# A change to a kernel

A Trainium2 kernel in raw Bass. Each change is traced through the code before it is run; then its result is given, and at the end why.

## The inputs

From the reference program:

~~~python
D_MODEL = 1024
BATCH = 1
SEQ = 256
DEPTH = 1
EPS = 1e-6
ROPE_THETA = 500000.0
Q_BLOCK = 128
MLA_HEADS = 8
MLA_Q_LORA = 256
MLA_KV_LORA = 128
MLA_NOPE = 64
MLA_ROPE = 32
MLA_V = 64
DSA_HEADS = 8
DSA_HEAD_DIM = 64
DSA_ROT = DSA_HEAD_DIM // 4
IDX_HEADS = 8
IDX_DIM = 64
IDX_ROT = IDX_DIM // 4
TOPK_MAX = 256
N_EXPERTS = 32
TOP_K = 4
D_FF = 1024
SWIGLU_LIMIT = 7.0
SWIGLU_ALPHA = 1.702
EXPERT_BLOCK = 256
IN_SPLITS = (MLA_Q_LORA, MLA_KV_LORA, MLA_ROPE,
             DSA_HEADS * DSA_HEAD_DIM, DSA_HEAD_DIM, DSA_HEAD_DIM,
             IDX_HEADS * IDX_DIM, IDX_DIM, IDX_HEADS,
             D_MODEL, D_MODEL)
D_IN = 256 + 128 + 32 + 512 + 64 + 64 + 512 + 64 + 8 + D_MODEL + D_MODEL
kernel_name = 'hybrid_mla_dsa_gated_moe_block'
_drawn_inputs = setup_inputs
def setup_inputs(seed: int = 0) -> dict:
    key = jax.random.key(seed)
    ks = jax.random.split(key, 20)
    f32 = jnp.float32
    L = DEPTH
    def nrm(k, shape, scale):
        return jax.random.normal(k, shape, f32) * scale
    def gain(k, shape):
        return 1.0 + 0.1 * jax.random.normal(k, shape, f32)
    return {
        'x': nrm(ks[0], (BATCH, SEQ, D_MODEL), 1.0),
        'positions': jnp.tile(jnp.arange(SEQ, dtype=jnp.int32)[None, :], (BATCH, 1)),
        'attn_norm_g': gain(ks[1], (L, D_MODEL)),
        'w_in': nrm(ks[2], (L, D_MODEL, D_IN), D_MODEL ** -0.5),
        'mla_q_norm_g': gain(ks[3], (L, MLA_Q_LORA)),
        'mla_w_uq': nrm(ks[4], (L, MLA_Q_LORA, MLA_HEADS * (MLA_NOPE + MLA_ROPE)), MLA_Q_LORA ** -0.5),
        'mla_kv_norm_g': gain(ks[5], (L, MLA_KV_LORA)),
        'mla_w_ukv': nrm(ks[6], (L, MLA_KV_LORA, MLA_HEADS * (MLA_NOPE + MLA_V)), MLA_KV_LORA ** -0.5),
        'w_branch_mla': nrm(ks[7], (L, MLA_HEADS * MLA_V, D_MODEL), (MLA_HEADS * MLA_V) ** -0.5),
        'w_branch_dsa': nrm(ks[8], (L, DSA_HEADS * DSA_HEAD_DIM, D_MODEL), (DSA_HEADS * DSA_HEAD_DIM) ** -0.5),
        'w_out': nrm(ks[9], (L, D_MODEL, D_MODEL), D_MODEL ** -0.5),
        'ffn_norm_g': gain(ks[10], (L, D_MODEL)),
        'router_w': nrm(ks[11], (L, D_MODEL, N_EXPERTS), D_MODEL ** -0.5),
        'router_b': nrm(ks[12], (L, N_EXPERTS), 0.01),
        'w_gate_up': nrm(ks[13], (L, N_EXPERTS, D_MODEL, 2 * D_FF), D_MODEL ** -0.5),
        'b_gate_up': nrm(ks[14], (L, N_EXPERTS, 2 * D_FF), 0.02),
        'w_down': nrm(ks[15], (L, N_EXPERTS, D_FF, D_MODEL), D_FF ** -0.5),
        'b_down': nrm(ks[16], (L, N_EXPERTS, D_MODEL), 0.02),
        'final_norm_g': gain(ks[17], (D_MODEL,)),
    }
def setup_inputs(seed=0):
    import zlib
    import numpy as np
    out = dict(_drawn_inputs(seed))
    spreads = {}
    factors = {'b_gate_up': 5.161, 'b_down': 5.973}
    for name, (base, spread) in spreads.items():
        noise = np.random.default_rng([zlib.crc32(name.encode()), seed]).standard_normal(out[name].shape)
        drawn = base * np.exp(spread * noise) if base else spread * noise
        out[name] = __import__('jax').numpy.asarray(drawn.astype(out[name].dtype))
    for name, factor in factors.items():
        out[name] = (out[name] * factor).astype(out[name].dtype)
    return out
~~~

## The kernel

This version passes the check below. Parts that the changes do not touch are left out, as marked.

~~~python
from contextlib import ExitStack
import numpy as np
import concourse.bass as bass
from concourse import mybir
ALU = mybir.AluOpType
ACT = mybir.ActivationFunctionType
AXX = mybir.AxisListType.X
F32 = mybir.dt.float32
F32R = mybir.dt.float32r
I32 = mybir.dt.int32
P = 128
TOKENS, D = 256, 1024
TT = TOKENS // P
EPS = 1e-6
# ... lines 15 to 20 stand in the diff
HD, ROT = 64, 16
TOPK = min(256, TOKENS // 4)
GATES_AT = Q_LORA + KV_LORA + ROPE + 2 * HEADS * HD + 3 * HD + HEADS
D_IN = GATES_AT + 2 * D
# ... lines 25 to 28 left out
EXPERTS, EXP_K, FF = 32, 4, 1024
LIMIT, ALPHA = 7.0, 1.702
SLOTS = 64
CHUNKS = TOKENS // SLOTS
TABLE = EXPERTS * (CHUNKS + 1)
KC = D // P
BLK = 512
UNIT = KC * BLK
HALF = BLK // 2
RING = 6
FRONT_UNITS = 13
GU_UNITS, DN_UNITS = 4, 2
UNITS = GU_UNITS + DN_UNITS
SLOTS_W = 2 * UNITS
PARTS = {7: 2, 8: 2, 9: 4, 10: 2, 11: 4}
ORDER = (6, 7, 1, 8, 2, 3, 4, 9, 10, 5, 0, 11)
Z_UNITS = [[(C_QI, 512)], [(C_KB, 128), (C_KI, HD + HEADS)], [(C_QB, 512)], [(0, C_QB)]]
BATCHES = [(0, (0, 1, 2, 3)), (0, (4, 5, 6, 7)),
# ... lines 47 to 53 stand in the diff
CONST = {"ident": P, "ones": P, "slot": P, "before": P, "causal": P, "invfreq": ROPE // 2}
CONST_AT = {}
for _name, _n in CONST.items():
    CONST_AT[_name] = sum(CONST[k] for k in CONST_AT)
KEPT = CONST_AT["before"]
def constants():
    r = np.arange(P)
    part = {
        "ident": np.eye(P),
        "before": (r[:, None] < r[None, :]),
        "ones": np.ones((P, P)),
        "slot": np.broadcast_to(r[None, :] % SLOTS, (P, P)),
# ... lines 66 to 70 left out
def build(nc, x, positions, attn_norm_g, w_in, mla_q_norm_g, mla_w_uq, mla_kv_norm_g, mla_w_ukv,
# ... lines 72 to 75 left out
    with ctx:
        def sb(name, shape, dt=F32, scope=ctx):
            return scope.enter_context(nc.sbuf_tensor(name, shape, dt))
        def sem(name):
            return ctx.enter_context(nc.semaphore(name))
        cst = sb("cst", [P, KEPT])
        xs = sb("x_res", [P, TT, D])
        bias_gu = sb("bias_gu", [P, EXPERTS, 16])
        stat = sb("stat", [P, 16])
        posc = sb("posc", [P, TT, TABLE])
        gates = sb("gates", [P, TT, TABLE])
        n_items = sb("n_items", [P, 2], I32)
        g_tok = sb("g_tok", [P, 2, 4])
        def fb(name, shape, dt=F32):
            return sb(name, shape, dt, front)
# ... lines 91 to 111 left out
        pick = fb("pick", [P, 3, TOKENS])
        allow = fb("allow", [P, TT, TOKENS])
# ... lines 114 to 117 left out
        mlaT = fb("mlaT", [P, 4, TOKENS])
        dsaT = fb("dsaT", [P, 4, TOKENS])
        sgT = fb("sgT", [P, KC, 2, TOKENS])
        hT = fb("hT", [P, KC, TOKENS])
        x1T = fb("x1T", [P, KC, TOKENS])
        x1T_flat = x1T[:, :, :].rearrange("p c t -> p (c t)")
        bgu = x1T_flat[0:EXPERTS, :]
        qmT = x1T_flat[0:QK, :].rearrange("p (h t) -> p h t", h=HEADS)
        bd = fb("bd", [P, D])
        sq = fb("sq", [P, D])
        rstd_row = sq[:, BLK:BLK + TOKENS]
# ... lines 129 to 135 stand in the diff
        g_q = fb("g_q", [P, 2])
        g_kv = fb("g_kv", [P, 1])
        pos_i = fb("pos_i", [P, TT], I32)
        pos_f = fb("pos_f", [P, TT])
# ... lines 140 to 144 left out
        top8 = fb("top8", [P, TT, 8])
# ... lines 146 to 148 left out
        rw = fb("rw", [P, KC, EXPERTS])
        rb = fb("rb", [P, EXPERTS])
# ... lines 151 to 161 left out
        final_g = raw[:, ORDER[0], 0:D]
        B = [ctx.enter_context(nc.psum_tensor(f"bank{i}", [P, BLK], F32)) for i in range(8)]
        ZB, TB, SB, VB = B[0:2], B[2:4], B[4:6], B[6:8]
        TURN = TB + SB
        IDX_BANKS = (SB, TB, SB)
        ACC, GU, PREP, DN = B[0:4], B[4:6], B[6], B[7]
        def const(name, rows=P):
            a = CONST_AT[name]
            if a < KEPT:
                return cst[0:rows, a:a + CONST[name]]
            return cst2[0:rows, a - KEPT:a - KEPT + CONST[name]]
        ident = const("ident")
        x_in = [sem(f"x_in{t}") for t in range(TT)]
        cst_in = sem("cst_in")
        cst2_in = sem("cst2_in")
# ... lines 177 to 183 stand in the diff
        raw_in = [sem(f"raw_in{i}") for i in range(SLOTS_W)]
        out_done = sem("out_done")
        act_step = sem("act_step")
        dve_step = sem("dve_step")
# ... lines 188 to 243 left out
        wo_ps = sem("wo_ps")
        x1_ok = sem("x1_ok")
        f_sq = sem("f_sq")
        f_ms = sem("f_ms")
        f_rt = sem("f_rt")
        x1T_ps = sem("x1T_ps")
        x1T_ok = sem("x1T_ok")
        x1T_last = sem("x1T_last")
        rw_ok = sem("rw_ok")
        lg_ps = sem("lg_ps")
        lg_mx = sem("lg_mx")
        lg_ex = sem("lg_ex")
        sel_ok = sem("sel_ok")
# ... lines 257 to 262 stand in the diff
        hot_ok = sem("hot_ok")
        gated_ok = sem("gated_ok")
        gath_ps = sem("gath_ps")
        gath_ev = sem("gath_ev")
# ... lines 267 to 306 left out
        U_UP, U_G, U_BR, U_WO = 4, 5, 9, 11
# ... lines 308 to 346 left out
            def step(ins):
                n[0] += 1
                ins.then_inc(signal, 1)
                eng.wait_ge(signal, n[0])
# ... lines 351 to 353 left out
        def _(sp):
            sp.dma_start(cst[:, :], consts[:, 0:KEPT]).then_inc(cst_in, 16)
            sp.dma_start(xs[:, 0, :], x[0, 0:P, :]).then_inc(x_in[0], 16)
            def load_front(n):
# ... lines 358 to 360 left out
                if n == 0:
                    c0, w = Z_UNITS[0][0]
                    for k, landed in enumerate((z_half, done)):
                        cs = slice(4 * k, 4 * k + 4)
                        sp.dma_start(unit3(0, w)[:, cs, :], w_in_v[:, cs, c0:c0 + w]).then_inc(landed, 16)
                elif n == 1:
                    at = 0
                    for c0, w in Z_UNITS[1]:
                        sp.dma_start(unit3(1, 200)[:, :, at:at + w], w_in_v[:, :, c0:c0 + w]).then_inc(done, 16)
                        at += w
                elif n < 4:
                    c0, w = Z_UNITS[n][0]
                    sp.dma_start(unit3(n, w), w_in_v[:, :, c0:c0 + w]).then_inc(done, 16)
# ... lines 374 to 376 left out
                elif n < U_BR:
                    c0 = GATES_AT + (n - U_G) * BLK
                    sp.dma_start(unit3(n), w_in_v[:, :, c0:c0 + BLK]).then_inc(done, 16)
                elif n < U_WO:
                    sp.dma_start(br_w[n - U_BR], w_br_v[n - U_BR]).then_inc(done, 16)
                else:
                    c0 = (n - U_WO) * BLK
                    sp.dma_start(unit3(n), w_out_v[:, :, c0:c0 + BLK]).then_inc(done, 16)
# ... lines 385 to 388 left out
            load_front(0)
            sp.dma_start(xs[:, 1, :], x[0, P:2 * P, :]).then_inc(x_in[1], 16)
            load_front(1)
# ... lines 392 to 399 stand in the diff
            sp.dma_start(g_tok[:, :, :], ffn_norm_g[0].rearrange("(h p c) -> p h c", h=2, c=4)).then_inc(bd_in, 16)
            for q in range(4):
                sp.dma_start(bd[q * EXPERTS:(q + 1) * EXPERTS, :], b_down[0]).then_inc(bd_in, 16)
# ... lines 403 to 409 left out
            used_up(sp, 7)
            load_gate_up(0, 2, ORDER[2])
            sp.wait_ge(s_mx, 12)
# ... lines 413 to 418 stand in the diff
            load_gate_up(1, 2, ORDER[6])
            load_gate_up(1, 3, ORDER[7])
            sp.wait_ge(br_ok, 2 * KC)
# ... lines 422 to 426 left out
            sp.wait_ge(lg_ps, 2)
            load_gate_up(2, 1, ORDER[11])
            def load_round(j, last):
                even = sp.snap((2 * j) % EXPERTS)
                odd = sp.snap((2 * j + 1) % EXPERTS)
                even_last = sp.snap((2 * j + (EXPERTS - 1)) % EXPERTS)
                even_next = sp.snap((2 * j + 2) % EXPERTS)
# ... lines 434 to 436 left out
                def load_parts(k, src):
                    sp.wait_ge(used, SLOTS_W * j + (k + 1 - SLOTS_W))
                    n = PARTS.get(k, 1)
                    for c in range(n):
                        at = slice(c * UNIT // n, (c + 1) * UNIT // n)
                        done = part_in[k][c] if c < n - 1 else raw_in[ORDER[k]]
                        sp.dma_start(raw[:, ORDER[k], at], src(at)).then_inc(done, 16)
# ... lines 444 to 471 left out
            sp.dma_start(out[0, 0:P, 0:BLK], xs[:, 0, 0:BLK]).then_inc(out_done, 16)
# ... lines 473 to 476 left out
        def _(pe):
            def gemm(o, lhs, rhs, n, start=True):
                for c in range(n):
                    mm = pe.matmul(o, lhs(c), rhs(c), start=start and c == 0, stop=c == n - 1)
                return mm
            def turned(o, src):
                return pe.transpose(o, src, ident)
# ... lines 484 to 489 left out
            def turn_x(t):
                pe.wait_ge(x_in[t], 16)
                for c in range(KC):
                    tr = turned(B[2 + 2 * t + c // 4][:, (c % 4) * P:(c % 4 + 1) * P], xs[:, t, c:D:KC])
# ... lines 494 to 642 left out
            def turn_probs(b):
# ... lines 644 to 646 left out
                for m in range(4):
                    at = (m % 2) * 2 + m // 2 if b >= 8 else m
                    tr = turned(TB[b % 2][:, at * P:(at + 1) * P], prob[:, b % 2, m * P:(m + 1) * P])
                tr.then_inc(pT_ps, 1)
            def values(b):
                t, heads = BATCHES[b]
                pe.wait_ge(pT_ok, b + 1)
                for kt in range(t + 1):
                    for n, h in enumerate(heads):
                        m = n * (t + 1) + kt
                        half = V_DIM * (h % 2)
                        mm = pe.matmul(VB[t][half:half + V_DIM, (h // 2) * P:(h // 2 + 1) * P], v_ml[:, kt, h, :],
                                       probT[:, b % 2, m * P:(m + 1) * P], start=kt == 0, stop=kt == t)
                mm.then_inc(pv_ps, 1)
            def pair_values(b):
# ... lines 662 to 665 left out
                at = (heads[0] // 2) * P
                for kt in range(t + 1):
                    for k in range(2):
                        mm = pe.matmul(VB[t][V_DIM * k:V_DIM * (k + 1), at:at + n], z_kv[:, kt, HD:2 * HD],
                                       probT[:, (b + k) % 2, kt * n:(kt + 1) * n], start=kt == 0, stop=kt == t)
                        if kt == t:
                            mm.then_inc(pv_ps, 1)
# ... lines 673 to 687 left out
            def branch(i, mc):
                o = (mlaT, dsaT)[i]
                return gemm(SB[mc % 2][:, i * TOKENS:(i + 1) * TOKENS],
# ... lines 691 to 699 left out
            for mc in range(KC):
                if mc >= 2:
                    pe.wait_ge(br_ok, 2 * (mc - 1) - 1)
                    branch(0, mc)
                branch(1, mc).then_inc(br_ps, 1)
            landed_front(pe, U_WO)
# ... lines 706 to 756 stand in the diff
                        mm = pe.matmul(PREP[half * SLOTS:(half + 1) * SLOTS, :], onehot[:, t, :],
                                       xs[:, t, half * BLK:(half + 1) * BLK], start=t == 0, stop=t == TT - 1)
                mm.then_inc(gath_ps, 1)
            def turn_tokens(i):
                pe.wait_ge(gath_ev, i + 1)
                for c in range(4):
                    tr = turned(PREP[:, c * P:(c + 1) * P], ev[:, c:BLK:4])
                tr.then_inc(xT_ps, 1)
# ... lines 765 to 770 stand in the diff
            pairs = pe.value_load(n_items[0:1, 1:2], min_val=EXPERTS // 2 - 2, max_val=EXPERTS * CHUNKS // 2 - 2) + 2
            def turn_scatter(i):
                pe.wait_ge(gated_ok, i + 1)
                for t in range(TT):
                    tr = turned(PREP[:, t * P:(t + 1) * P], gated[:, t, :])
                tr.then_inc(sc_ps, 1)
            def scatter(i):
                pe.wait_ge(sc_ok, i + 1)
                pe.wait_ge(dn_ev, i + 1)
                for t in range(TT):
                    for half in range(2):
                        rows = slice(half * SLOTS, (half + 1) * SLOTS)
                        mm = pe.matmul(ACC[2 * t + half][:, :], scat[rows, t * P:(t + 1) * P], ev[rows, :],
                                       start=False, stop=True, skip_group_check=True)
                    mm.then_inc(scat_ps, 1)
            def start_sums():
                pe.wait_ge(gT_ok, 1)
                pe.wait_ge(bd_in, 16 * 5)
                for t in range(TT):
                    for n in range(2):
                        rows = slice((2 * t + n) * EXPERTS, (2 * t + n + 1) * EXPERTS)
                        mm = pe.matmul(ACC[2 * t + n][:, :], gateT[rows, t * P:(t + 1) * P], bd[rows, n * BLK:(n + 1) * BLK],
                                       start=True, stop=True)
                mm.then_inc(sums_ok, 1)
            def gate_up(j, odd, u, parted=False):
# ... lines 796 to 803 left out
                last = u == GU_UNITS - 1
                for k in range(2):
                    b, c = u // 2, 2 * (u % 2) + k
                    for pair in range(2):
                        if parted:
                            landed_part(pe, j, place, 2 * k + pair)
                        for half in range(2):
                            at = k * 2 * FF + pair * FF + half * BLK
                            mm = pe.matmul(GU[pair][half * SLOTS:(half + 1) * SLOTS, :], xT[:, c, b, :],
                                           w[:, at:at + BLK], start=u == 0 and k == 0, stop=last and k == 1)
                        if last and k == 1 and pair == 0:
                            mm.then_inc(glu_ps, 1)
                mm.then_inc(used, 1)
            def down(j, odd, u, parted=False, chunks=range(4)):
# ... lines 818 to 823 left out
                for c in chunks:
                    if parted:
                        landed_part(pe, j, place, c)
                    for half in range(2):
                        at = c * D + half * BLK
                        mm = pe.matmul(DN[half * SLOTS:(half + 1) * SLOTS, :], actT[:, c, u, :], w[:, at:at + BLK],
# ... lines 830 to 832 left out
            def last_down(j, u, chunks):
# ... lines 834 to 837 left out
                for c in chunks:
                    landed_part(pe, j, place, c)
                    for q, bank in enumerate(GU):
                        for half in range(2):
                            at = c * D + half * BLK + q * HALF
                            mm = pe.matmul(bank[half * SLOTS:(half + 1) * SLOTS, 0:HALF], xT[:, c, u, :], w[:, at:at + HALF],
# ... lines 844 to 921 left out
        def _(act):
# ... lines 923 to 979 left out
            act.copy(stat[:, 6:7], stat[:, 10:11]).then_inc(c_sq, 1)
            act.wait_ge(c_ms, 1)
            act.activation(stat[:, 7:11], stat[:, 7:11], ACT.Sqrt).then_inc(c_rt, 1)
# ... lines 983 to 986 left out
            for t in range(TT):
                act.wait_ge(up_ps, 2 * t + 1)
                q_flat = q_ml[:, t, :, :].rearrange("p h d -> p (h d)")
                act.activation(q_flat[:, 0:BLK], SB[0][:, :], ACT.Copy, scale=stat[:, 11 + t:12 + t]).then_inc(up_a, 1)
                act.activation(q_flat[:, BLK:768], SB[1][:, 0:256], ACT.Copy, scale=stat[:, 11 + t:12 + t]).then_inc(up_a, 1)
                act.wait_ge(up_ps, 2 * t + 2)
                for j in range(2):
                    src = VB[j][:, :].rearrange("p (h d) -> p h d", h=4)
                    act.activation(k_ml[:, t, 4 * j:4 * j + 4, 0:NOPE], src[:, :, 0:NOPE], ACT.Copy,
                                   scale=stat[:, 13 + t:14 + t]).then_inc(up_a, 1)
            gate_evac()
            for j in range(4):
                act.wait_ge(mT_ps, 2 * j + 1)
                act.copy(qmT[:, 2 * j:2 * j + 2, :].rearrange("p h t -> p (h t)"), TURN[2 * j % 4][0:QK, :]).then_inc(mq_ok, 1)
# ... lines 1001 to 1009 left out
            def out_of(b):
                if b % 6 in (1, 5):
# ... lines 1012 to 1014 left out
                    act.copy(to[:, :, t * P:(t + 1) * P], VB[t][:, :].rearrange("p (j q) -> p j q", j=4)).then_inc(pv_ok, 1)
            exps(0)
            for b in range(12):
# ... lines 1018 to 1024 left out
                    gate_evac()
                act.wait_ge(pT_ps, b + 1)
                act.copy(probT[:, b % 2, :], TB[b % 2][:, :]).then_inc(pT_ok, 1)
            out_of(11)
# ... lines 1029 to 1058 stand in the diff
                act.wait_ge(sc_ps, i + 1)
                act.copy(scat, PREP[:, 0:TOKENS]).then_inc(sc_ok, 1)
            def glu_out(i):
                act.wait_ge(glu_ps, i + 1)
                if not isinstance(i, int) or i > 0:
                    act.wait_ge(act_ok, i)
                act.copy(ev_gu[:, 0, :], GU[0][:, :]).then_inc(glu_ev, 1)
            def sigmoid(i):
                act.wait_ge(glu_ok, i + 1)
                act.activation(sig, glu, ACT.Sigmoid, scale=ALPHA).then_inc(sig2_ok, 1)
            def down_out(down_done):
                act.wait_ge(used, down_done)
                act.copy(ev[:, :], DN[:, :]).then_inc(dn_ev, 1)
# ... lines 1072 to 1092 left out
            act.copy(ev[:, 0:HALF], GU[0][:, 0:HALF]).then_inc(dn_ev, 1)
            act.wait_ge(used, UNITS * items)
            act.copy(ev[:, HALF:BLK], GU[1][:, 0:HALF]).then_inc(dn_ev, 1)
            def squared(t, n):
                act.activation(raw[:, ORDER[10 + n], t * BLK:(t + 1) * BLK], ACC[2 * t + n][:, :], ACT.Square,
                               scale=D ** -0.5, accum_out=stat[:, 7 + 2 * t + n:8 + 2 * t + n]).then_inc(y_sq, 1)
            def y_root(t):
                act.wait_ge(y_half, t + 1)
                act.wait_ge(y_sq, 2 * t + 2)
                act.activation(stat[:, 4 + t:5 + t], stat[:, 8 + 2 * t:9 + 2 * t], ACT.Sqrt,
                               bias=stat[:, 2 + t:3 + t]).then_inc(y_rt, 1)
            def scaled(t, n):
                at = slice(n * BLK, (n + 1) * BLK)
                act.wait_ge(fin_r, t + 1)
                act.wait_ge(yg_ok, 2 * t + 2)
                act.activation(xs[:, t, at], xs[:, t, at], ACT.Copy, scale=stat[:, t:t + 1]).then_inc(o_act, 1)
# ... lines 1109 to 1119 left out
            for n in range(2):
                at = slice(n * BLK, (n + 1) * BLK)
# ... lines 1122 to 1124 left out
        def _(dve):
# ... lines 1126 to 1139 left out
            dve.memset(stat[:, 14:15], 1.0).then_inc(one_ok, 1)
            dve.wait_ge(g_in_in, 16)
            def hidden(t):
                for k in range(2):
                    dve.wait_ge(hT_ps, 2 * t + k + 1)
                    dve.tensor_tensor(hT[:, 4 * k:4 * k + 4, t * P:(t + 1) * P], B[2 + 2 * t + k][:, :].rearrange("p (c n) -> p c n", c=4),
                                      g_in[:, 4 * k:4 * k + 4].unsqueeze(2).to_broadcast([P, 4, P]), ALU.mult).then_inc(hT_ok, 1)
            def x_rstd(t):
                dve.wait_ge(x_sq, t + 1)
                dve.tensor_scalar(stat[:, 2 + t:3 + t], stat[:, t:t + 1], 1.0 / D, EPS, ALU.mult, ALU.add).then_inc(x_ms, 1)
                dve.wait_ge(x_rt, t + 1)
                dve.reciprocal(stat[:, t:t + 1], stat[:, 4 + t:5 + t]).then_inc(x_rs, 1)
                dve.wait_ge(x_rs, t + 1)
                dve.tensor_scalar(diag[:, t, :], ident, stat[:, t:t + 1], None, ALU.mult).then_inc(diag_ok, 1)
# ... lines 1154 to 1159 left out
            for t in range(TT):
                dve.tensor_scalar(ang[:, 1, t, :], const("invfreq"), pos_f[:, t:t + 1], None, ALU.mult)
                last = dve.tensor_scalar(ang[:, 0, t, :], const("invfreq"), pos_f[:, t:t + 1], None, ALU.mult)
# ... lines 1163 to 1169 left out
            for _ in range(3):
                part = float((np.float32(rest).view(np.uint32) & np.uint32(0xFFFFF000)).view(np.float32))
                rest -= part
                step(dve.scalar_tensor_tensor(out=ang[:], in0=turns[:], scalar=-part, in1=ang[:], op0=ALU.mult, op1=ALU.add))
            step(dve.tensor_scalar(ang[:, 0], ang[:, 0], float(np.pi / 2), None, ALU.add))
# ... lines 1175 to 1178 left out
            dve.tensor_copy(rstd_row, B[6][:, 0:TOKENS]).then_inc(row_ok, 1)
# ... lines 1180 to 1183 left out
            step(rotate(z_kv[:, :, 2 * HD:3 * HD].unsqueeze(2)[:, :, :, 0:ROT], 1, ROT // 2, 2))
            step(dve.tensor_scalar(w_idx[:, :, :], z_kv[:, :, 3 * HD:3 * HD + HEADS], HEADS ** -0.5, None, ALU.mult))
            step(dve.tensor_copy(kk[:, :, :, :], z_kv[:, :, 2 * HD:3 * HD].unsqueeze(2).to_broadcast([P, TT, 2, HD])))
            rotate(z_qi[:, :, :].rearrange("p t (h d) -> p t h d", h=HEADS)[:, :, :, 0:ROT], HEADS, ROT // 2, 2).then_inc(qi_rot, 1)
# ... lines 1188 to 1195 stand in the diff
                dve.wait_ge(idx_rl, b + 1)
                for m, h in enumerate(heads):
                    src = prob[:, b % 2, m * w:(m + 1) * w]
                    if h == 0:
                        ins = dve.tensor_scalar(score[:, t, 0:w], src, w_idx[:, t, h:h + 1], None, ALU.mult)
                    else:
                        ins = dve.scalar_tensor_tensor(out=score[:, t, 0:w], in0=src, scalar=w_idx[:, t, h:h + 1],
                                                       in1=score[:, t, 0:w], op0=ALU.mult, op1=ALU.add)
# ... lines 1204 to 1207 left out
            for t in range(TT):
                last = dve.tensor_tensor(score[:, t, t * P:(t + 1) * P], score[:, t, t * P:(t + 1) * P], const("causal"), ALU.add)
            step(last)
            def topk():
                for t in range(TT):
# ... lines 1213 to 1221 left out
                    thr = top8[:, t, 7:8]
# ... lines 1223 to 1233 left out
            dve.tensor_scalar(stat[:, 9:11], stat[:, 9:11], 1.0 / KV_LORA, EPS, ALU.mult, ALU.add).then_inc(c_ms, 1)
            for c in range(2):
                dve.wait_ge(c_ps, 1)
                last = dve.tensor_scalar(c_qT[:, c, :], TB[0][:, c * TOKENS:(c + 1) * TOKENS], g_q[:, c:c + 1], None, ALU.mult)
            last.then_inc(c_ok, 1)
            dve.wait_ge(c_ps, 2)
            dve.tensor_scalar(c_kvT[:, :], TB[1][:, 0:TOKENS], g_kv[:, 0:1], None, ALU.mult).then_inc(c_ok, 1)
            dve.wait_ge(c_rt, 1)
            dve.reciprocal(stat[:, 11:15], stat[:, 7:11]).then_inc(c_rs, 1)
# ... lines 1243 to 1246 left out
            for t in range(TT):
                dve.wait_ge(up_ps, 2 * t + 2)
                dve.wait_ge(up_a, 4 * t + 4)
                for j in range(2):
                    src = VB[j][:, :].rearrange("p (h d) -> p h d", h=4)
                    dve.tensor_scalar(v_ml[:, t, 4 * j:4 * j + 4, :], src[:, :, NOPE:NOPE + V_DIM],
                                      stat[:, 13 + t:14 + t], None, ALU.mult).then_inc(up_d, 1)
# ... lines 1254 to 1257 left out
            def masked(b):
                t, heads = (BATCHES + PAIR_BATCHES)[b]
                w, n = P * (t + 1), len(heads)
                scale = (QK if b < 6 else HD) ** -0.5
# ... lines 1262 to 1277 left out
            def normalised(b):
# ... lines 1279 to 1282 left out
                step(dve.reciprocal(den[:, b % 2, 0:n], den[:, b % 2, 0:n]))
                dve.tensor_tensor(pr, pr, den[:, b % 2, 0:n].unsqueeze(2).to_broadcast([P, n, w]), ALU.mult).then_inc(p_ok, 1)
# ... lines 1285 to 1293 left out
            for mc in range(KC):
                dve.wait_ge(br_ps, mc + 1)
                dve.wait_ge(sig_ok, mc // 2 + 1)
                sg = sgT[:, mc, :, :].rearrange("p a t -> p (a t)")
# ... lines 1298 to 1354 stand in the diff
                                            stat[:, t:t + 1], ALU.is_equal, ALU.mult)
                hot.then_inc(hot_ok, 1)
            def weigh_tokens(i):
                for t in range(TT):
                    gd = dve.tensor_scalar(gated[:, t, :], const("slot"), posc[:, t, bass.ds(i, 1)],
# ... lines 1360 to 1366 stand in the diff
            step(dve.tensor_reduce(r_s[:, 0, 0:1], r_s[:, 0, 1:4], AXX, ALU.add))
            dve.tensor_scalar(n_items[:, 0:1], r_s[:, 0, 0:1], float(EXPERTS - 2), None, ALU.add)
            dve.tensor_scalar(n_items[:, 1:2], r_s[:, 0, 0:1], 0.5, float(EXPERTS // 2 - 2), ALU.mult, ALU.add).then_inc(n_ok, 1)
            dve.wait_ge(n_ok, 1)
            items = dve.value_load(n_items[0:1, 0:1], min_val=EXPERTS - 2, max_val=EXPERTS * CHUNKS - 2) + 2
# ... lines 1372 to 1374 left out
            def tokens_in(i):
                dve.wait_ge(xT_ps, i + 1)
                dve.tensor_tensor(xT[:, :, :, :], PREP[:, :].rearrange("p (c h s) -> p c h s", c=4, h=2),
                                  g_tok[:, :, :].rearrange("p h c -> p c h").unsqueeze(3).to_broadcast([P, 4, 2, SLOTS]),
                                  ALU.mult).then_inc(xT_ok, 1)
            def activate(i, last=False):
                e = i % EXPERTS if isinstance(i, int) else dve.snap(i % EXPERTS)
                def add_bias(pair):
                    dve.wait_ge(turn_ps, 2 * i + (pair + 1))
                    dve.tensor_tensor(gub[:, pair, :].rearrange("p (j s) -> p j s", s=SLOTS),
                                      GU[pair][:, :].rearrange("p (j s) -> p j s", s=SLOTS),
                                      bias_gu[:, bass.ds(e, 1), 8 * pair:8 * pair + 8].rearrange("p a j -> p (a j)")
                                      .unsqueeze(2).to_broadcast([P, 8, SLOTS]), ALU.add).then_inc(bias_ok, 1)
# ... lines 1388 to 1401 left out
                dve.scalar_tensor_tensor(out=lin, in0=lin, scalar=1.0, in1=glu, op0=ALU.add, op1=ALU.mult).then_inc(prod_ok, 1)
# ... lines 1403 to 1419 left out
            for t in range(TT):
                for n in range(2):
                    at = slice(n * BLK, (n + 1) * BLK)
# ... lines 1423 to 1522 left out
~~~

## The check

Each version is built for the chip and then run in the instruction-level simulator with its race detector on. The run must end, and the outputs must be finite and agree with the reference within bounds. A version can fail by a data race, a semaphore race, a deadlock, NaN or inf, wrong values, a read of memory that it has not written, or a refusal by the build. The simulator fills memory that was never written with NaN and refuses most reads of bytes that still belong to an earlier tile.

## Change 1, to the kernel above

~~~diff
--- before.py
+++ after.py
@@ -15,6 +15,7 @@
 THETA = 500000.0
 NEG = -1.0e30
 REMOVED = -3.0e38
+ABSENT = 3.0e38
 HEADS = 8
 Q_LORA, KV_LORA, NOPE, ROPE, V_DIM = 256, 128, 64, 32, 64
 QK = NOPE + ROPE
@@ -47,7 +48,7 @@
            (1, (0, 1)), (1, (2, 3)), (1, (4, 5)), (1, (6, 7))]
 PAIR_BATCHES = [(0, (0, 2, 4, 6)), (0, (1, 3, 5, 7)),
                 (1, (0, 2)), (1, (1, 3)), (1, (4, 6)), (1, (5, 7))]
-WARM = (4, 10, 6, 4)
+WARM = (2, 4, 3, 4)
 GATES_IDX = (2,)
 GATES_ATT = (0, 1, 2, 3, 4, 5, 6, 7, 8, 9, 10)
 GATES_FIRST = (6, 8, 10)
@@ -129,7 +130,9 @@
         z_kv = sq[:, 0:TT * 200].rearrange("p (t n) -> p t n", t=TT)
         gateT = fb("gateT", [P, BLK])
         cst2 = fb("cst2", [P, SLOTS + SLOTS + 2 * P])
-        lg, r_a, r_b, sel, gate, pm = (fb(f"route{k}", [P, TT, EXPERTS]) for k in range(6))
+        lg, r_a, r_b, gate, pm = (fb(f"route{k}", [P, TT, EXPERTS]) for k in range(5))
+        selx = fb("selx", [P, 1 + TT, EXPERTS])
+        sel = selx[:, 1:1 + TT, :]
         r_s = fb("r_s", [P, TT, 4])
         g_in = fb("g_in", [P, KC])
         g_ffn = fb("g_ffn", [P, KC])
@@ -177,7 +180,8 @@
         early_in = sem("early_in")
         g_in_in = sem("g_in_in")
         small_in = sem("small_in")
-        SMALL = 16 * 6
+        SMALL = 16 * 4
+        router_in = sem("router_in")
         bd_in = sem("bd_in")
         final_in = sem("final_in")
         part_in = {k: [sem(f"part_in{k}_{c}") for c in range(n - 1)] for k, n in PARTS.items()}
@@ -257,6 +261,8 @@
         gate_ok = sem("gate_ok")
         gates_ok = sem("gates_ok")
         pos_ps = sem("pos_ps")
+        tot_ps = sem("tot_ps")
+        zero_ok = sem("zero_ok")
         gT_ps = sem("gT_ps")
         gT_ok = sem("gT_ok")
         n_ok = sem("n_ok")
@@ -392,8 +398,6 @@
             sp.dma_start(bgu, b_gate_up[0]).then_inc(small_in, 16)
             sp.dma_start(g_q[:, :], mla_q_norm_g[0].rearrange("(p c) -> p c", c=2)).then_inc(small_in, 16)
             sp.dma_start(g_kv[:, :], mla_kv_norm_g[0].rearrange("(p c) -> p c", c=1)).then_inc(small_in, 16)
-            sp.dma_start(rw[:, :, :], router_w[0].rearrange("(p c) n -> p c n", c=KC)).then_inc(small_in, 16)
-            sp.dma_start(g_ffn[:, :], ffn_norm_g[0].rearrange("(p c) -> p c", c=KC)).then_inc(small_in, 16)
             sp.dma_start(rb[:, :], router_b[0].partition_broadcast(P)).then_inc(small_in, 16)
             load_front(2)
             load_front(3)
@@ -413,6 +417,8 @@
             load_gate_up(0, 3, ORDER[3])
             used_up(sp, 8)
             load_gate_up(1, 0, ORDER[4])
+            sp.dma_start(rw[:, :, :], router_w[0].rearrange("(c p) n -> p c n", p=P)).then_inc(router_in, 16)
+            sp.dma_start(g_ffn[:, :], ffn_norm_g[0].rearrange("(c p) -> p c", p=P)).then_inc(router_in, 16)
             used_up(sp, 9)
             load_gate_up(1, 1, ORDER[5])
             used_up(sp, 10)
@@ -706,51 +712,59 @@
             landed_front(pe, U_WO + 1)
             pe.wait_ge(g_ok, 16)
             pe.wait_ge(pT_ok, 12)
-            def project(t, n):
-                for c in range(KC):
+            def project(t, n, chunks=range(KC)):
+                for c in chunks:
                     if t == 0 and n == 0:
                         pe.wait_ge(br_ok, 2 * (c + 1))
                     mm = pe.matmul(B[2 * t + n][:, :], mT[:, c, t * P:(t + 1) * P], unit3(U_WO + n)[:, c, :],
                                    start=c == 0, stop=c == KC - 1)
-                mm.then_inc(wo_ps, 1)
-            def turn_x1(t):
-                pe.wait_ge(x1_ok, 2 * t + 2)
-                for c in range(KC):
-                    tr = turned(B[4 + 2 * t + c // 4][:, (c % 4) * P:(c % 4 + 1) * P], xs[:, t, c:D:KC])
-                    if c % 4 == 3:
-                        tr.then_inc(x1T_ps, 1)
-            def logits(t):
-                gemm(B[3 * t][:, 0:EXPERTS], lambda c: x1T[:, c, t * P:(t + 1) * P],
-                     lambda c: rw[:, c, :], KC).then_inc(lg_ps, 1)
+                if KC - 1 in chunks:
+                    mm.then_inc(wo_ps, 1)
+            def turn_x1(t, chunks, bank):
+                pe.wait_ge(x1_ok, 2 * t + chunks[0] // 4 + 1)
+                for k, c in enumerate(chunks):
+                    tr = turned(bank[:, k * P:(k + 1) * P], xs[:, t, c * P:(c + 1) * P])
+                tr.then_inc(x1T_ps, 1)
+            def logits(t, chunks=range(KC)):
+                for c in chunks:
+                    mm = pe.matmul(B[t][:, 0:EXPERTS], x1T[:, c, t * P:(t + 1) * P], rw[:, c, :], start=c == 0, stop=c == KC - 1)
+                if KC - 1 in chunks:
+                    mm.then_inc(lg_ps, 1)
             def stay_warm(n):
                 for _ in range(n):
-                    pe.matmul(B[1][:, 0:P], const("ones"), ident, start=True, stop=True)
+                    pe.matmul(B[2][:, 0:P], const("ones"), ident, start=True, stop=True)
             project(0, 0)
             project(0, 1)
-            project(1, 0)
-            turn_x1(0)
-            project(1, 1)
+            project(1, 0, range(4))
+            turn_x1(0, range(4), B[4])
+            turn_x1(0, range(4, 8), B[5])
+            project(1, 0, range(4, 8))
+            project(1, 1, range(4))
+            turn_x1(1, range(4), B[6])
             pe.wait_ge(x1T_ok, 2)
             pe.wait_ge(rw_ok, 1)
             logits(0)
+            project(1, 1, range(4, 8))
+            pe.wait_ge(x1T_ok, 3)
+            logits(1, range(4))
+            turn_x1(1, range(4, 6), B[7])
+            turn_x1(1, range(6, 8), B[5])
             stay_warm(WARM[0])
-            turn_x1(1)
-            pe.wait_ge(x1T_ok, 3)
             pe.wait_ge(x1T_last, 1)
-            logits(1)
+            logits(1, range(4, 6))
+            pe.wait_ge(x1T_ok, 4)
+            logits(1, range(6, 8))
             stay_warm(WARM[1])
-            pe.wait_ge(sel_ok, TT)
             ones, before = const("ones"), const("before")
             pe.wait_ge(cst2_in, 16)
-            pe.matmul(B[7][:, 0:32], before, sel[:, 0, :], start=True, stop=True)
-            pe.matmul(B[7][:, 32:64], ones, sel[:, 0, :], start=True, stop=False)
-            pe.matmul(B[7][:, 32:64], before, sel[:, 1, :], start=False, stop=True)
-            pe.matmul(B[7][:, 64:96], ones, sel[:, 0, :], start=True, stop=False)
-            pe.matmul(B[7][:, 64:96], ones, sel[:, 1, :], start=False, stop=True).then_inc(pos_ps, 1)
-            pe.wait_ge(gates_ok, 1)
+            pe.wait_ge(zero_ok, 1)
+            pe.wait_ge(sel_ok, TT)
+            pe.matmul(B[7][:, 0:64], ones, selx[:, 0:2, :].rearrange("p t e -> p (t e)"), start=True, stop=False)
+            pe.matmul(B[7][:, 0:64], before, selx[:, 1:3, :].rearrange("p t e -> p (t e)"), start=False, stop=True)\
+                .then_inc(pos_ps, 1)
             for t in range(TT):
-                tr = turned(B[2][:, t * P:(t + 1) * P], gates[:, t, 0:P])
-            tr.then_inc(gT_ps, 1)
+                mm = pe.matmul(B[4][:, 0:EXPERTS], ones, sel[:, t, :], start=t == 0, stop=t == TT - 1)
+            mm.then_inc(tot_ps, 1)
             def gather():
                 for t in range(TT):
                     for half in range(2):
@@ -765,6 +779,10 @@
             stay_warm(WARM[2])
             pe.wait_ge(hot_ok, 1)
             gather()
+            pe.wait_ge(gates_ok, 1)
+            for t in range(TT):
+                tr = turned(B[2][:, t * P:(t + 1) * P], gates[:, t, 0:P])
+            tr.then_inc(gT_ps, 1)
             turn_tokens(0)
             stay_warm(WARM[3])
             pe.wait_ge(n_ok, 1)
@@ -1029,30 +1047,36 @@
             for mc in range(0, KC, 2):
                 act.wait_ge(sg_ok, KC + mc + 2)
                 act.activation(sgT[:, mc:mc + 2, :, :], sgT[:, mc:mc + 2, :, :], ACT.Sigmoid).then_inc(sig_ok, 1)
-            def x1T_out(j):
-                t, a = j // 2, (j % 2) * 4
-                act.wait_ge(x1T_ps, j + 1)
-                act.copy(x1T[:, a:a + 4, t * P:(t + 1) * P], B[4 + j][:, :].rearrange("p (c t) -> p c t", c=4)).then_inc(x1T_ok, 1)
-            for t in range(TT):
-                act.wait_ge(x1_ok, 2 * t + 2)
-                step(act.activation(sq[:, :], xs[:, t, :], ACT.Square, accum_out=stat[:, t:t + 1]))
-                act.copy(stat[:, 6:7], stat[:, t:t + 1]).then_inc(f_sq, 1)
-                if t == 1:
-                    x1T_out(2)
+            def x1T_out(j, t, c0, n, bank):
+                act.wait_ge(x1T_ps, j)
+                act.copy(x1T[:, c0:c0 + n, t * P:(t + 1) * P], bank[:, 0:n * P].rearrange("p (c t) -> p c t", c=n)).then_inc(x1T_ok, 1)
+            def x1_root(t):
                 act.wait_ge(f_ms, t + 1)
                 act.activation(stat[:, 4 + t:5 + t], stat[:, 2 + t:3 + t], ACT.Sqrt).then_inc(f_rt, 1)
-                if t == 0:
-                    x1T_out(0)
-                    x1T_out(1)
+            def x1_square(t, n):
+                act.wait_ge(x1_ok, 2 * t + n + 1)
+                at = slice(n * BLK, (n + 1) * BLK)
+                act.activation(sq[:, at], xs[:, t, at], ACT.Square, scale=D ** -0.5,
+                               accum_out=stat[:, 7 + 2 * t + n:8 + 2 * t + n]).then_inc(f_sq, 1)
+            x1_square(0, 0)
+            x1_square(0, 1)
+            x1T_out(1, 0, 0, 4, B[4])
+            x1T_out(2, 0, 4, 4, B[5])
+            x1_root(0)
+            x1_square(1, 0)
+            x1T_out(3, 1, 0, 4, B[6])
+            x1_square(1, 1)
+            x1T_out(5, 1, 6, 2, B[5])
+            x1_root(1)
             for t in range(TT):
                 act.wait_ge(lg_mx, t + 1)
                 act.activation(r_b[:, t, :], lg[:, t, :], ACT.Exp, bias=r_s[:, t, 0:1]).then_inc(lg_ex, 1)
-            act.wait_ge(gT_ps, 1)
-            act.copy(gateT[:, 0:TOKENS], B[2][:, 0:TOKENS]).then_inc(gT_ok, 1)
             def tokens_out(i):
                 act.wait_ge(gath_ps, i + 1)
                 act.copy(ev[:, :], PREP[:, :]).then_inc(gath_ev, 1)
             tokens_out(0)
+            act.wait_ge(gT_ps, 1)
+            act.copy(gateT[:, 0:TOKENS], B[2][:, 0:TOKENS]).then_inc(gT_ok, 1)
             act.wait_ge(n_ok, 1)
             items = act.value_load(n_items[0:1, 0:1], min_val=EXPERTS - 2, max_val=EXPERTS * CHUNKS - 2) + 2
             def scatter_out(i):
@@ -1188,8 +1212,6 @@
             dve.wait_ge(bgu_ps, 1)
             dve.tensor_copy(bias_gu[:, :, :], B[7][:, :].rearrange("p (j e) -> p e j", e=EXPERTS)).then_inc(bgu_ok, 1)
             dve.wait_ge(small_in, SMALL)
-            dve.tensor_tensor(rw[:, :, :], rw[:, :, :], g_ffn[:, :].unsqueeze(2).to_broadcast([P, KC, EXPERTS]),
-                              ALU.mult).then_inc(rw_ok, 1)
             for b in range(6):
                 t, heads = PAIR_BATCHES[b]
                 w = P * (t + 1)
@@ -1298,57 +1320,49 @@
                 dve.tensor_tensor(sg, sg, SB[mc % 2][:, :], ALU.mult).then_inc(br_ok, 1)
                 dve.wait_ge(br_ok, 2 * mc + 1)
                 dve.tensor_tensor(mT[:, mc, :], sg[:, 0:TOKENS], sg[:, TOKENS:2 * TOKENS], ALU.add).then_inc(br_ok, 1)
-            def residual(t):
-                for n in range(2):
-                    dve.wait_ge(wo_ps, 2 * t + n + 1)
-                    at = slice(n * BLK, (n + 1) * BLK)
-                    dve.tensor_tensor(xs[:, t, at], xs[:, t, at], B[2 * t + n][:, :], ALU.add).then_inc(x1_ok, 1)
+            dve.wait_ge(router_in, 32)
+            dve.tensor_tensor(rw[:, :, :], rw[:, :, :], g_ffn[:, :].unsqueeze(2).to_broadcast([P, KC, EXPERTS]),
+                              ALU.mult).then_inc(rw_ok, 1)
+            dve.memset(selx[:, 0, :], 0.0).then_inc(zero_ok, 1)
+            def residual(t, n):
+                dve.wait_ge(wo_ps, 2 * t + n + 1)
+                at = slice(n * BLK, (n + 1) * BLK)
+                dve.tensor_tensor(xs[:, t, at], xs[:, t, at], B[2 * t + n][:, :], ALU.add).then_inc(x1_ok, 1)
             def mean(t):
-                dve.wait_ge(f_sq, t + 1)
-                dve.tensor_scalar(stat[:, 2 + t:3 + t], stat[:, t:t + 1], 1.0 / D, EPS, ALU.mult, ALU.add).then_inc(f_ms, 1)
+                dve.wait_ge(f_sq, 2 * t + 2)
+                dve.tensor_scalar(stat[:, 2 + t:3 + t], stat[:, 7 + 2 * t:8 + 2 * t], stat[:, 8 + 2 * t:9 + 2 * t], EPS,
+                                  ALU.add, ALU.add).then_inc(f_ms, 1)
             def root(t):
                 dve.wait_ge(f_rt, t + 1)
                 step(dve.reciprocal(stat[:, t:t + 1], stat[:, 4 + t:5 + t]))
             def route(t):
-                step(dve.scalar_tensor_tensor(out=lg[:, t, :], in0=B[3 * t][:, 0:EXPERTS],
+                dve.wait_ge(lg_ps, t + 1)
+                step(dve.scalar_tensor_tensor(out=lg[:, t, :], in0=B[t][:, 0:EXPERTS],
                                               scalar=stat[:, t:t + 1], in1=rb[:, :], op0=ALU.mult, op1=ALU.add))
                 step(dve.max(top8[:, t, :], lg[:, t, :]))
+                step(dve.memset(top8[:, t, EXP_K:8], ABSENT))
                 dve.tensor_scalar(r_s[:, t, 0:1], top8[:, t, 0:1], -1.0, None, ALU.mult).then_inc(lg_mx, 1)
-                thr = top8[:, t, EXP_K - 1:EXP_K]
-                dve.tensor_scalar(sel[:, t, :], lg[:, t, :], thr, 0.0, ALU.is_gt, ALU.add, accum_out=r_s[:, t, 1:2])
-                step(dve.tensor_scalar(r_a[:, t, :], lg[:, t, :], thr, None, ALU.is_equal))
-                dve.tensor_tensor_scan(pm[:, t, :], r_a[:, t, :], r_a[:, t, :], 0.0, ALU.add, ALU.max)
-                step(dve.tensor_scalar(r_s[:, t, 1:2], r_s[:, t, 1:2], -1.0, float(EXP_K), ALU.mult, ALU.add))
-                step(dve.scalar_tensor_tensor(out=r_a[:, t, :], in0=pm[:, t, :], scalar=r_s[:, t, 1:2], in1=r_a[:, t, :],
-                                              op0=ALU.is_le, op1=ALU.mult))
-                dve.tensor_tensor(sel[:, t, :], sel[:, t, :], r_a[:, t, :], ALU.add).then_inc(sel_ok, 1)
-            residual(0)
+                step(dve.match_replace(r_a[:, t, :], top8[:, t, :], lg[:, t, :], REMOVED))
+                dve.tensor_scalar(sel[:, t, :], r_a[:, t, :], REMOVED, None, ALU.is_equal).then_inc(sel_ok, 1)
+            residual(0, 0)
+            residual(0, 1)
             mean(0)
             root(0)
-            residual(1)
+            residual(1, 0)
+            route(0)
+            residual(1, 1)
             dve.wait_ge(x1T_ps, 4)
-            dve.tensor_copy(x1T[:, 4:8, P:2 * P], B[7][:, :].rearrange("p (c t) -> p c t", c=4)).then_inc(x1T_last, 1)
+            dve.tensor_copy(x1T[:, 4:6, P:2 * P], B[7][:, 0:2 * P].rearrange("p (c t) -> p c t", c=2)).then_inc(x1T_last, 1)
             mean(1)
-            dve.wait_ge(lg_ps, 1)
-            route(0)
             root(1)
-            dve.wait_ge(lg_ps, 2)
             route(1)
+            def positions_of(c):
+                return dve.tensor_scalar(posc[:, :, c * EXPERTS:(c + 1) * EXPERTS], pm[:, :, :], -1.0 - SLOTS * c, None, ALU.add)
             dve.wait_ge(sel_ok, TT)
-            dve.wait_ge(lg_ex, TT)
-            step(dve.tensor_tensor(r_b[:, :, :], r_b[:, :, :], sel[:, :, :], ALU.mult))
-            step(dve.tensor_reduce(r_s[:, :, 2:3], r_b[:, :, :], AXX, ALU.add))
-            step(dve.reciprocal(r_s[:, :, 3:4], r_s[:, :, 2:3]))
-            dve.tensor_tensor(gate[:, :, :], r_b[:, :, :], r_s[:, :, 3:4].to_broadcast([P, TT, EXPERTS]), ALU.mult).then_inc(gate_ok, 1)
-            dve.wait_ge(gate_ok, 1)
-            dve.tensor_copy(gates[:, :, :].rearrange("p t (c e) -> p t c e", e=EXPERTS),
-                            gate[:, :, :].unsqueeze(2).to_broadcast([P, TT, CHUNKS + 1, EXPERTS])).then_inc(gates_ok, 1)
             dve.wait_ge(pos_ps, 1)
             step(dve.scalar_tensor_tensor(out=pm[:, :, :], in0=B[7][:, 0:64].rearrange("p (t e) -> p t e", t=TT), scalar=1.0,
-                                          in1=sel[:, :, :], op0=ALU.add, op1=ALU.mult))
-            for c in range(CHUNKS + 1):
-                last = dve.tensor_scalar(posc[:, :, c * EXPERTS:(c + 1) * EXPERTS], pm[:, :, :], -1.0 - SLOTS * c, None, ALU.add)
-            step(last)
+                                          in1=sel, op0=ALU.add, op1=ALU.mult))
+            step(positions_of(0))
             def pick_tokens(i):
                 for t in range(TT):
                     hot = dve.tensor_scalar(onehot[:, t, :], const("slot")[:, 0:SLOTS], posc[:, t, bass.ds(i, 1)],
@@ -1360,7 +1374,20 @@
                                            gates[:, t, bass.ds(i, 1)], ALU.is_equal, ALU.mult)
                 gd.then_inc(gated_ok, 1)
             pick_tokens(0)
-            step(dve.tensor_reduce(r_s[:, 0, 0:1], B[7][:, 64:96], AXX, ALU.max))
+            dve.wait_ge(lg_ex, TT)
+            step(dve.tensor_tensor(r_b[:, :, :], r_b[:, :, :], sel, ALU.mult))
+            step(dve.tensor_reduce(r_s[:, :, 2:3], r_b[:, :, :], AXX, ALU.add))
+            step(dve.reciprocal(r_s[:, :, 3:4], r_s[:, :, 2:3]))
+            dve.tensor_tensor(gate[:, :, :], r_b[:, :, :], r_s[:, :, 3:4].to_broadcast([P, TT, EXPERTS]), ALU.mult).then_inc(gate_ok, 1)
+            dve.wait_ge(gate_ok, 1)
+            dve.tensor_copy(gates[:, :, :].rearrange("p t (c e) -> p t c e", e=EXPERTS),
+                            gate[:, :, :].unsqueeze(2).to_broadcast([P, TT, CHUNKS + 1, EXPERTS])).then_inc(gates_ok, 1)
+            dve.wait_ge(gates_ok, 1)
+            for c in range(1, CHUNKS + 1):
+                last = positions_of(c)
+            step(last)
+            dve.wait_ge(tot_ps, 1)
+            step(dve.tensor_reduce(r_s[:, 0, 0:1], B[4][:, 0:EXPERTS], AXX, ALU.max))
             for c in range(1, CHUNKS):
                 last = dve.tensor_scalar(r_s[:, 0, c:c + 1], r_s[:, 0, 0:1], float(SLOTS * c), float(EXPERTS), ALU.is_gt, ALU.mult)
             step(last)
~~~

### Trace

1. Hunks in order.
 - Constants: `ABSENT = 3.0e38`; `WARM` becomes (2, 4, 3, 4).
 - Buffers: `sel` becomes a view of `selx` [P, 3, 32], plane 0 extra.
 - Semaphores: `SMALL` 6 to 4 loads, new `router_in`, `tot_ps`, `zero_ok`.
 - SP: `rw` and `g_ffn` move later, with layout `(c p)`.
 - PE: `project`, `turn_x1` and `logits` are chunked. Logits use B[0], B[1]; turns use B[4], B[5], B[6], B[7], B[5]; `stay_warm` moves from B[1] to B[2]. Positions go to B[7], totals to B[4], and the gate transposes into B[2] move after `gather()`.
 - - ACT: half-row squares, four of the five turn groups, and the `gateT` copy moves after `tokens_out(0)`.
 - DVE: `rw` scaling moves, `residual` is split, `route` uses `match_replace`, and the gate work moves behind `pick_tokens(0)`.

2. Loads. `small_in` is raised by `bgu`, `g_q`, `g_kv` and `rb`: 4 × 16 = 64 = `SMALL`. `router_in` gets 2 × 16 = 32, and DVE waits 32, the full total, before scaling `rw`. Row d of `router_w` goes to partition d % 128, chunk d // 128. `turn_x1` turns `xs[:, t, c * P:(c + 1) * P]`, the same split, and `g_ffn` follows it. The three layouts agree.

3. Do the chunked turns and counts match? PE raises `x1T_ps` as 1 (t0, 0-3, B[4]), 2 (t0, 4-7, B[5]), 3 (t1, 0-3, B[6]), 4 (t1, 4-5, B[7]), 5 (t1, 6-7, B[5]). ACT waits 1, 2, 3, 5 with matching banks and chunks; DVE waits 4 and copies B[7][:, 0:256]. `x1_ok` thresholds are `2 * t + chunks[0] // 4 + 1`: 1, 2, 3, 4, 4, in DVE's residual order. B[5] is rewritten only after `x1T_ok` 3, past the second ACT copy. `logits(1)` waits 3, then `x1T_last`, then `x1T_ok` 4 for chunks 6-7. These agree.

4. Is there a cycle? DVE `root(0)` needs `f_rt` 1. ACT reaches it after turns 1 and 2, which need only `x1_ok` 2, already raised. `route(0)` needs `lg_ps` 1, and `logits(0)` needs `x1_ok` 3 (given by `residual(1, 0)` just before), `x1T_ok` 2 and `rw_ok`. `residual(1, 1)` needs `wo_ps` 4, raised by PE after logits 0 with no further DVE wait. `mean(1)` needs `f_sq` 4; ACT's `x1_square(1, 1)` needs `x1_ok` 4. `root(1)` needs ACT past turn 5, available from PE after `x1_ok` 4. The chain runs forward.

5. Do split accumulation groups survive? `project(1, 0)` is open in B[2] while turns write B[4] and B[5]; `project(1, 1)` in B[3] beside B[6] and logits in B[0]; `logits(1)` in B[1] beside B[7], B[5] and B[2]. The bits cleared by a `first_mm` cover one bank, as the Trainium skill's PSUM page states, so no open group is cleared. B[0] and B[1] were read by residual before `x1_ok` 2, which PE has seen.

6. Routing. `dve.max` gives the top eight; slots 4-7 become 3.0e38, which no logit equals, and `match_replace` marks four entries `REMOVED`. Each of these is stepped, and `sel` is then one at four places. The positions matmul gives `before·sel0` for t = 0 (plane 0 zeroed, `zero_ok` waited) and `ones·sel0 + before·sel1` for t = 1. B[7] was read by the DVE copy before `sel_ok` 2. The values are right.

7. The mean adds `stat[:, 7+2t]` and `stat[:, 8+2t]`, each scaled by 1/D through `D ** -0.5` inside Square, plus EPS. Both halves have `f_sq`. This is the same quantity as before.

8. Totals in B[4] are read by DVE after `tot_ps`. The later GU writes to B[4] come after PE's `pe.wait_ge(n_ok, 1)`, and `n_ok` follows that reduce. B[6] is free for `gather()` because `x1T_ok` 3 was waited. Closed by the `n_ok` wait.

9. `stay_warm` now writes `B[2][:, 0:P]`. Calls 0 to 2: is B[2] in use? For WARM[0], PE has passed `x1_ok` 4, so `residual(1, 0)` has read B[2]. WARM[1] and WARM[2] run before the gate transposes, and the only live reader is gone. Those three are safe.

10. Call 3. The PE order is:
 `gather()`; `pe.wait_ge(gates_ok, 1)`; two `turned(B[2][:, t * P:(t + 1) * P], gates[:, t, 0:P])` with `gT_ps`; `turn_tokens(0)`; `stay_warm(WARM[3])`; `pe.wait_ge(n_ok, 1)`.
 With WARM[3] = 4, four matmuls write B[2][:, 0:128]. The ACT reader is `act.wait_ge(gT_ps, 1)`, `act.copy(gateT[:, 0:TOKENS], B[2][:, 0:TOKENS]).then_inc(gT_ok, 1)`.

11. Does something between make PE wait for that copy? `turn_tokens(0)` waits only `gath_ev` 1. ACT raises it in `tokens_out(0)`, which the change places before the `gateT` copy. So `gath_ev` 1 says nothing of the copy. `gT_ok` is waited in `start_sums()`, whose sums need `gateT`; between the transposes and the warm matmuls there is no such wait. `n_ok` comes after the warm calls, and is a DVE signal that does not depend on `gateT` either. Before the change the warm calls wrote B[1], so the bank was not shared.

12. By hand: `gath_ev` is probably 1 before `gates_ok`, since the gate arithmetic is now long and after `pick_tokens(0)`. PE finishes the turns, raises `gT_ps`, and goes straight through four transposes into B[6] and then the warm matmuls. ACT starts its 256-column copy at `gT_ps`. The write and the read of B[2] columns 0-127 have no edge on any schedule. The PSUM page also warns that two engines in one bank and quadrant at once raise a collision. If the write lands first, `gateT` for tokens 0-127 becomes ones, since `ones.T @ ident` is all ones, and the bias sums go wrong; the missing order comes first.

13. Remaining places. `r_s[:, 0, 0:1]` is overwritten only after `lg_ex` 2, so ACT's bias read is done. `posc` chunks 1-4 are written after `pick_tokens(0)`, which reads chunk 0. `gates` is written before `gates_ok`, which PE waits. Elided lines do not stand between the PE calls of step 10.

14. Forecast: the counts, banks and routing arithmetic hold, with no deadlock seen. The one fault is the fourth warm-up call overwriting B[2] while ACT copies the turned gates, ordered by no semaphore on any schedule. The race detector should report it, ahead of any comparison of values.

Verdict before the run: it fails with a data race (chance of passing: 4 in 100).

### Result

The version was refused by the build.

~~~text
ValueError: Your last dimension for in_ffn_norm_g ap.ap=[[1, 128], [128, 8]] isn't contiguous! This results in O(n) DMAs for 1 element each. Fix or silence with `dma_start(..., allow_slow_non_contiguous=True)` or `with nc.allow_non_contiguous_dma(reason=...)`, which add [1, 1] padding
  line 1547, in kernel: build(nc, *args)
  line 359, in build: @block.sync
  line 421, in _: sp.dma_start(g_ffn[:, :], ffn_norm_g[0].rearrange("(c p) -> p c", p=P)).then_inc(router_in, 16)
~~~

## Trying a fix

The message refuses the `g_ffn` load. Its source pattern is `[[1, 128], [128, 8]]`: with "(c p) -> p c" a partition's eight gains lie 128 elements apart, so the last dimension has step 128. The old "(p c)" form had step 1; change 1 altered it. Restoring that form would need both halves of x1 before any turn. A repair must give contiguous runs, or allow the other kind in one of the two ways that the message names, while keeping chunks 0-3 in the first half. `g_tok` shows such a split, "(h p c)", whose last step is 1. `rw`, `g_ffn` and `turn_x1` must share it: row h * 512 + 4 * p + c goes to partition p, chunk 4 * h + c. `router_in` then totals 48. No other printed load has this slip. The race of steps 10-12 would remain, so `stay_warm` moves to B[3], whose last reader finished at `x1_ok` 4.

~~~diff
--- before.py
+++ after.py
@@ -418,6 +418,9 @@
             used_up(sp, 8)
             load_gate_up(1, 0, ORDER[4])
-            sp.dma_start(rw[:, :, :], router_w[0].rearrange("(c p) n -> p c n", p=P)).then_inc(router_in, 16)
-            sp.dma_start(g_ffn[:, :], ffn_norm_g[0].rearrange("(c p) -> p c", p=P)).then_inc(router_in, 16)
+            for hf in range(2):
+                sp.dma_start(rw[:, 4 * hf:4 * hf + 4, :],
+                             router_w[0, hf * BLK:(hf + 1) * BLK, :].rearrange("(p c) n -> p c n", c=4)).then_inc(router_in, 16)
+            sp.dma_start(g_ffn[:, :].rearrange("p (h c) -> p h c", h=2),
+                         ffn_norm_g[0].rearrange("(h p c) -> p h c", h=2, c=4)).then_inc(router_in, 16)
             used_up(sp, 9)
             load_gate_up(1, 1, ORDER[5])
@@ -724,5 +727,5 @@
                 pe.wait_ge(x1_ok, 2 * t + chunks[0] // 4 + 1)
                 for k, c in enumerate(chunks):
-                    tr = turned(bank[:, k * P:(k + 1) * P], xs[:, t, c * P:(c + 1) * P])
+                    tr = turned(bank[:, k * P:(k + 1) * P], xs[:, t, (c // 4) * BLK + c % 4:(c // 4 + 1) * BLK:4])
                 tr.then_inc(x1T_ps, 1)
             def logits(t, chunks=range(KC)):
@@ -733,5 +736,5 @@
             def stay_warm(n):
                 for _ in range(n):
-                    pe.matmul(B[2][:, 0:P], const("ones"), ident, start=True, stop=True)
+                    pe.matmul(B[3][:, 0:P], const("ones"), ident, start=True, stop=True)
             project(0, 0)
             project(0, 1)
@@ -1321,5 +1324,5 @@
                 dve.wait_ge(br_ok, 2 * mc + 1)
                 dve.tensor_tensor(mT[:, mc, :], sg[:, 0:TOKENS], sg[:, TOKENS:2 * TOKENS], ALU.add).then_inc(br_ok, 1)
-            dve.wait_ge(router_in, 32)
+            dve.wait_ge(router_in, 48)
             dve.tensor_tensor(rw[:, :, :], rw[:, :, :], g_ffn[:, :].unsqueeze(2).to_broadcast([P, KC, EXPERTS]),
                               ALU.mult).then_inc(rw_ok, 1)
~~~

The gain load now ends in runs of four elements, and the router rows, gains and turned columns follow one split, so the logits are unchanged sums. DVE waits for all three loads. B[3] has no reader between `x1_ok` 4 and `start_sums()`, which begins there with `start=True`. The risks are a use of `g_ffn` or B[3] in left-out lines, a further race in the reordered routing that the refusal hid, or a refused use of `match_replace`. Chance of passing: 79 in 100.

The patched version passed the check.

The run confirms that both refusal and race checks are quiet for all edits together, though not on a chip. The patch cures the refusal: the gains' last dimension has step 1. It gives up the `(c p)` layout and its contiguous turned columns (now step 4), and adds one `router_w` load; the half-row turns stay. No run tested the move to `B[3]` alone, so the need for it rests on the printed lines.

## Why change 1 failed

The builder wants a contiguous last dimension in a DMA's access pattern, unless the kernel allows the other kind in one of the two ways that the message names; that rule comes from the message. The Trainium skill's page "DMA: Bandwidth & Descriptors" gives the cost of the other kind, one descriptor per element. What protected the gains before was `"(p c) -> p c"` with `c=KC`, which kept c innermost at step 1. The neighbouring `rw` load kept n last, 32 contiguous elements, under either layout, so it was never the one refused.

On a chip. The build refuses this version, so no program exists and nothing reaches a chip.

The trace in hindsight. Step 2 failed. It worked out "the same split, and `g_ffn` follows it" and closed with "The three layouts agree", testing only which element reaches which partition. That part holds, but it took for granted that the new access pattern was acceptable to the builder, and never wrote out its steps.

Steps 10 to 12 named another fault: `stay_warm(WARM[3])` writes `B[2]` with no wait for ACT's `gateT` copy. The printed lines support it, though no run shows it, because the build stopped first. The patched version does not have it: the transposes and the copy stay in `B[2]`, while the warm matmuls use `B[3]`. Step 14's "The one fault" was false, and so was its forecast that the race detector would report: a build refusal comes before any race.

To carry over. When a change alters a DMA's access pattern, write out its steps and counts and check that the last dimension has step 1, or that the kernel explicitly allows a non-contiguous one. This is separate from checking that the layout is right.
